# A change to a kernel

A Trainium2 kernel in Tile. Each change is traced through the code before it is run; then its result is given, and at the end why.

## The inputs

From the reference program:

~~~python
D_MODEL = 1024
BATCH = 1
SEQ = 512
DEPTH = 2
HEAD_DIM = 64
BLOCK = 128
LRU_WIDTH = D_MODEL // 2
LRU_BLOCKS = 8
LRU_BLOCK = LRU_WIDTH // LRU_BLOCKS
CONV_WIDTH = 4
LRU_C = 8.0
FOX_HEADS = (D_MODEL // 2) // HEAD_DIM
DIL_HEADS = (D_MODEL // 2) // HEAD_DIM
DIL_PATTERN = ((128, 1), (512, 4), (2048, 16))
SWA_Q_HEADS = (D_MODEL // 2) // HEAD_DIM
SWA_KV_HEADS = 2
SWA_WINDOW = 128
MEM_LEN = 256
XA_HEADS = 4
XA_HEAD_DIM = D_MODEL // XA_HEADS
D_FF = 4 * D_MODEL
ROPE_THETA = 10000.0
EPS = 1e-6
N_EVEN = (DEPTH + 1) // 2
N_ODD = DEPTH // 2
FOX_W = FOX_HEADS * HEAD_DIM
DIL_W = DIL_HEADS * HEAD_DIM
SWA_QW = SWA_Q_HEADS * HEAD_DIM
SWA_KW = SWA_KV_HEADS * HEAD_DIM
AB_IN = 2 * LRU_WIDTH + 3 * FOX_W + FOX_HEADS
AB_MIX = LRU_WIDTH + FOX_W
CD_IN = 3 * DIL_W + SWA_QW + 2 * SWA_KW
CD_MIX = DIL_W + SWA_QW
N_A_LAYERS = (DEPTH + 1) // 2
N_B_LAYERS = DEPTH - N_A_LAYERS
GDN_HEADS = 8
GDN_HEAD_DIM = 128
GDN_WIDTH = GDN_HEADS * GDN_HEAD_DIM
GDN_CONV = 4
def setup_inputs(seed=0):
    out = dict(first_inputs(seed))
    for name, value in second_inputs(seed + 1).items():
        if name != "x":
            out[name + "_2"] = value
    return out
def setup_inputs(seed=0):
    import zlib
    import numpy as np
    out = dict(_drawn_inputs(seed))
    spreads = {}
    factors = {'lru_b_a': 6.303,
     'lru_b_i': 4.944,
     'cd_norm': 2.838,
     'cd_sink': 8.0,
     'xa_norm': 5.18,
     'xa_mem_norm': 3.857,
     'gdn_norm_w_2': 8.0,
     'cmp_k_pos_2': 8.0,
     'cmp_k_w1_2': 3.69,
     'cmp_k_w2_2': 3.899,
     'cmp_v_pos_2': 6.273,
     'ln_mix_g_2': 3.076,
     'ln_mix_b_2': 3.234,
     'ln_ffn_g_2': 3.741,
     'ln_ffn_b_2': 3.547,
     'moe_b_grp_2': 8.0,
     'moe_b_rt_2': 8.0}
    for name, (base, spread) in spreads.items():
        noise = np.random.default_rng([zlib.crc32(name.encode()), seed]).standard_normal(out[name].shape)
        drawn = base * np.exp(spread * noise) if base else spread * noise
        out[name] = jnp.asarray(drawn.astype(out[name].dtype))
    for name, factor in factors.items():
        out[name] = (out[name] * factor).astype(out[name].dtype)
    return out
~~~

## The kernel

This version passes the check below. Parts that the changes do not touch are left out, as marked.

~~~python
import math
from contextlib import ExitStack
import numpy as np
import concourse.bass as bass
import concourse.tile as tile
from concourse import mybir
F32 = mybir.dt.float32
F32R = mybir.dt.float32r
I32 = mybir.dt.int32
AF = mybir.ActivationFunctionType
OP = mybir.AluOpType
AX = mybir.AxisListType
BUFS = {"t": 6, "x": 16, "h": 4, "y": 10, "P": 3, "PT": 3, "bc": 2, "ws": 4, "wh": 3, "wl": 3}
BANKS = {"lin": 2, "pt": 1, "s": 3, "o": 2}
S = 512
D = 1024
NT = 4
EPS = 1e-6
BIG = 1e30
ORDER = (0, 1, 4, 5, 8, 9, 12, 13, 2, 6, 10, 14, 3, 7, 11, 15)
ALPHA = 4.0 ** 0.25
CAP = 128
def rd(ap):
    return ap.bitcast(F32)
class Kern:
    def __init__(self, ctx, tc, A, O, dbg=()):
        self.tc, self.nc, self.A, self.O, self.dbg = tc, tc.nc, A, O, dbg
# ... lines 28 to 32 left out
        self.ps = pool("psum", bufs=1, space=bass.MemoryType.PSUM)
        self.dp = pool("scratch", bufs=1, space=bass.MemoryType.DRAM)
        self.uid = 0
    def t(self, name="t", dt=F32, tag="t", cols=S):
        self.uid += 1
        return self.ap.tile([128, cols], dt, tag=tag, name=f"{name}_{self.uid}", bufs=BUFS[tag])
    def T(self, name="T", tag="y", dt=F32):
        return self.t(name, dt, tag, 1024)
# ... lines 41 to 45 left out
    def tiles(self, name, n, tag="y"):
        out = []
        for _ in range(n // 2):
            out += self.pair(name, tag)
        return out
    def small(self, shape, name="s", dt=F32, tag=None, bufs=4):
        self.uid += 1
        n = int(np.prod(shape[1:]))
        if tag is None:
            tag, bufs = f"s{n}", 8 if n <= 2 else bufs
        return self.sp.tile(list(shape), dt, tag=tag, name=f"{name}_{self.uid}", bufs=bufs)
    def psum(self, tag):
        self.uid += 1
        return self.ps.tile([128, 512], F32, tag=tag, name=f"{tag}_{self.uid}", bufs=BANKS[tag])
# ... lines 60 to 84 left out
        (eng or self.nc.vector).tensor_tensor(l, src, rd(h), op=OP.subtract)
# ... lines 86 to 91 left out
        x = self.wp.tile([128, 1024], F32, tag="ws", name=f"raw_{self.uid}", bufs=BUFS["ws"])[:src.shape[0], :src.shape[1]]
# ... lines 93 to 98 left out
        ws = new("ws", F32)
        wh, wl = (self.T("w", tag, F32R)[:, :kp * cols] for _ in range(2)) if tag else (new("wh", F32R), new("wl", F32R))
        nc.sync.dma_start(ws, src)
        nc.scalar.activation(wh, ws, AF.Copy)
        nc.vector.tensor_tensor(wl, ws, rd(wh), op=OP.subtract)
# ... lines 104 to 119 left out
    def lin_f(self, w, chunks, xs, evac, N=S, cols=128):
# ... lines 121 to 125 left out
    def lin_t(self, w, chunks, xs, evac, cols=256, N=S):
# ... lines 127 to 130 left out
    def lin_1(self, ws, t, xs, evac, cols=256):
# ... lines 132 to 135 left out
    def lin_s(self, name, cols, xs, evac, put):
# ... lines 137 to 139 left out
        pt = self.psum("pt")
# ... lines 141 to 143 left out
    def rms_prep(self, hT, gcol, N=S, scaled=True):
        nc = self.nc
        xs, acc, done = [], None, []
# ... lines 147 to 153 left out
        for k in range(len(hT)):
            sq = self.t("sq")[:, :N]
# ... lines 156 to 240 left out
    def pv(self, o, P, nk, vs):
        nc = self.nc
        nb = nk // 128
        pt = self.psum("o")
# ... lines 245 to 257 left out
    def pair_out(self, ob, ys):
        pt = self.psum("o")
# ... lines 260 to 263 left out
    def out_f(self, name, off, ys, halves=(0, 1), chunks=range(8)):
# ... lines 265 to 274 left out
        self.ident = self.const("c_ident")
# ... lines 276 to 286 left out
    def ab(self):
        nc, A = self.nc, self.A
        V = VCOL
        vec = self.vec
        xs, rms = self.rms_prep(self.hT, V["ab_norm"])
# ... lines 292 to 327 left out
        at = self.small((128, 32), "at", F32R, tag="at", bufs=1)
        nc.vector.tensor_tensor(at.rearrange("p (q h) -> p q h", q=NT), i4[:, :, 0:8], i4[:, :, 8:16], op=OP.add)
        ys, parts = [None] * 8, [None] * 4
# ... lines 331 to 427 left out
        xs, rms = self.rms_prep(self.hT, V["cd_norm"])
# ... lines 429 to 448 left out
        ys = [self.pair("y", "y", F32R) for _ in range(4)]
# ... lines 450 to 513 left out
    def mem_prep(self):
        self.mem_load()
        rms = self.rms_prep(self.memT, 0, 256, scaled=False)[1]
        def put():
            r, bc = rms()
# ... lines 519 to 525 left out
        xs = []
# ... lines 527 to 545 left out
    def xa(self, l):
        nc, V = self.nc, VCOL
        xs, rms = self.rms_prep(self.hT, V["xa_norm"] + 8 * l)
# ... lines 549 to 562 left out
        ys = []
        for hp in range(2):
            PT = [[self.T("PT", "x", F32R).rearrange("p (b s) -> p b s", b=2) for _ in range(2)] for _ in range(2)]
            for qb in range(NT):
# ... lines 567 to 575 left out
                for i in range(2):
                    nc.scalar.activation(P[:, i * 256:(i + 1) * 256], p[:, i * 256:(i + 1) * 256], AF.Exp,
                                         bias=mn[:, i:i + 1], scale=-1.0, accum_out=den[:, i:i + 1])
# ... lines 579 to 581 left out
                pt = self.psum("o")
# ... lines 583 to 599 left out
        xs, rms = self.rms_prep(self.hT, V["mlp_norm"] + 8 * l)
# ... lines 601 to 616 left out
    def first(self):
# ... lines 618 to 627 left out
        cs = self.tconst("c_rope")
# ... lines 629 to 653 left out
    def gdn(self):
        nc, xs = self.nc, self.xs
# ... lines 656 to 667 left out
        f3 = lambda x: x.rearrange("p (t h) -> p t h", t=NT)
# ... lines 669 to 730 left out
        ys = self.ys = [self.rpair("gy") for _ in range(8)]
# ... lines 732 to 749 left out
    def gdn_group(self, grp):
        nc, xs, wv, lvl = self.nc, self.xs, self.gconv, self.lvl
# ... lines 752 to 757 left out
        def conv_silu(p, tile_no, s):
# ... lines 759 to 764 left out
            nc.scalar.activation(th, y, AF.Tanh, scale=0.5)
            nc.vector.scalar_tensor_tensor(s, th, 1.0, y, op0=OP.add, op1=OP.mult)
        def tok_major(s):
            p = self.psum("pt")
            for n in range(NT):
                nc.tensor.transpose(p[:, n * 128:(n + 1) * 128], s[:, n * 128:(n + 1) * 128], self.ident)
            return n3(p)
        KQ = [self.T("KQ", "x").rearrange("p (k s) -> p k s", k=2) for _ in range(2)]
        ktok, vtok = u4(self.T("ktok", "x")), u4(self.T("vtok", "x"))
        ss = self.small((128, 16), "ss", tag="gA", bufs=3)
        def ev_kq(part):
            def ev(i, p):
# ... lines 777 to 783 left out
                for n in range(NT):
                    c = part * 8 + 2 * n + i
                    nc.scalar.activation(jk[:, n * 128:(n + 1) * 128], p[:, n], AF.Square, scale=0.5, accum_out=ss[:, c:c + 1])
            return ev
        def ev_v(i, p):
# ... lines 789 to 792 left out
            nc.vector.tensor_tensor(vtok[:, :, i], tok_major(s), b.to_broadcast([128, NT, 128]), op=OP.mult)
# ... lines 794 to 804 left out
        s1, s2, eg, bias = (self.small((128, 8), n, tag=f"gs{n}", bufs=3) for n in ("s1", "s2", "eg", "bias"))
        nc.vector.tensor_tensor(g16(bias), g16(lr[:, :8]), mine(self.gc), op=OP.subtract)
# ... lines 807 to 811 left out
        for k in range(2):
            nc.tensor.transpose(pr[:8, k * 128:(k + 1) * 128], rho[:, k * 8:(k + 1) * 8], self.ident)
        self.split(pr[:8, :256], rows[:8], rows[32:40])
        B_, Q_ = self.T("B"), self.T("Q")
        B, Q = u4(B_), u4(Q_)
        for n in range(NT):
            cs = slice(n * 128, (n + 1) * 128)
            pe, pk = self.psum("s"), self.psum("s")
            e4 = lambda x: x.rearrange("p (i k c) -> p i k c", i=2, k=2)
            E = self.t("E", tag="bc")
            for i in range(2):
                u = 2 * n + i
                nc.tensor.matmul(pe[:, i * 256:(i + 1) * 256], self.identr, self.gmask, start=True, stop=False)
                nc.tensor.matmul(pe[:, i * 256:(i + 1) * 256], self.gsel[:, u:u + 1].to_broadcast([128, 128]), rows, start=False, stop=True)
                nc.scalar.activation(E[:, i * 256:(i + 1) * 256], pe[:, i * 256:(i + 1) * 256], AF.Exp, bias=col(bias, n, i))
                nc.tensor.matmul(pk[:, i * 256:(i + 1) * 256], KQ[i][:, 0, cs], KQ[i][:, :, cs], start=True, stop=True)
# ... lines 828 to 830 left out
        X, Y = self.T("X"), self.T("Y")
# ... lines 832 to 844 left out
        for b in (2, 4, 8):
# ... lines 846 to 848 left out
            def product(o, io, x, ix, y, iy):
                blocks, sq = [[34 * b, nb]], [[16, b], [1, b]]
                if b == 2:
# ... lines 852 to 856 left out
                    nc.vector.tensor_tensor(quart(o, *io, blocks + sq), *pr, op=OP.add)
                else:
# ... lines 859 to 862 left out
                    nc.vector.tensor_reduce(quart(o, *io, blocks + sq), pr, axis=AX.X, op=OP.add)
# ... lines 864 to 867 left out
        for hf in range(2):
            p = self.psum("s")
            for j in range(4):
                nc.tensor.transpose(p[:, j * 128:(j + 1) * 128], ublk(X, 4 * hf + j), self.ident)
            self.copy(Y[:, hf * S:(hf + 1) * S], p)
        for li, b in enumerate((16, 32, 64)):
# ... lines 874 to 876 left out
            Z = self.T("Z")
            pz = self.psum("s")
            if b == 64:
# ... lines 880 to 882 left out
                nc.scalar.activation(zs, pz[64:], AF.Copy)
# ... lines 884 to 895 left out
            nc.vector.tensor_tensor(zv, pzv, mk[:, None].to_broadcast([128, 8, q, b]), op=OP.mult)
# ... lines 897 to 906 left out
        ot = self.T("ot", "h")
        ss = self.small((128, 8), "oss", tag="gss", bufs=4)
        Sp = None
        for n in range(NT):
            cs = slice(n * 128, (n + 1) * 128)
            r = self.t("r")
            if n:
                pa = self.psum("o")
                for i in range(2):
                    nc.tensor.matmul(pa[:, i * 128:(i + 1) * 128], KQ[i][:, 0, cs], Sp[:, i * 128:(i + 1) * 128], start=True, stop=True)
                for i in range(2):
                    nc.tensor.matmul(pa[:, 256 + i * 128:256 + (i + 1) * 128], KQ[i][:, 1, cs], Sp[:, i * 128:(i + 1) * 128], start=True, stop=True)
# ... lines 919 to 922 left out
                for i in range(2):
                    nc.scalar.activation(o1[:, i * 128:(i + 1) * 128], pa[:, 256 + i * 128:384 + i * 128], AF.Copy, scale=col(eg, n, i))
# ... lines 925 to 929 left out
            nc.scalar.activation(vn[:, :256], pv[:, :256], AF.Copy)
            i2 = lambda x: x.rearrange("p (i c) -> p i c", i=2)
            nc.vector.tensor_tensor(i2(vn[:, 256:]), i2(pv[:, :256]), s2[:, 2 * n:2 * n + 2, None].to_broadcast([128, 2, 128]), op=OP.mult)
            for i in range(2):
                nc.tensor.matmul(pv[:, 256 + i * 128:384 + i * 128], Q[:, n, i], vn[:, i * 128:(i + 1) * 128], start=True, stop=True)
            if n < NT - 1:
                p2 = self.psum("o")
                Sn = self.t("S")
                for i in range(2):
                    nc.tensor.matmul(p2[:, i * 128:(i + 1) * 128], ktok[:, n, i], vn[:, 256 + i * 128:384 + i * 128], start=True, stop=True)
                for i in range(2):
                    sl = slice(i * 128, (i + 1) * 128)
# ... lines 942 to 950 left out
            for i in range(2):
                jk = self.small((128, 128), "jk", tag="dg", bufs=2)
                nc.scalar.activation(jk, oc[:, i * 128:(i + 1) * 128], AF.Square, accum_out=ss[:, 2 * n + i:2 * n + i + 1])
# ... lines 954 to 957 left out
    def out_moe(self, wname, ys, layer, out=None):
        nc = self.nc
        z = [self.T("z", "y" if layer == 0 else "h") for _ in range(NT)]
# ... lines 961 to 967 left out
        def ev(c, t, p, first=True, last=True):
            cs = slice(c * 256, (c + 1) * 256)
            if first:
                nc.vector.scalar_tensor_tensor(z[t][:, cs], z[t][:, cs], ALPHA, p, op0=OP.mult, op1=OP.add)
            else:
                nc.vector.tensor_tensor(z[t][:, cs], p, z[t][:, cs], op=OP.add)
            if last:
                nc.vector.bn_stats(st[:, t, 6 * c:6 * c + 6], z[t][:, cs])
        w, rb, wsum = self.router(layer)
        cut = layer == 1
# ... lines 978 to 987 left out
        G, Bv = self.big_row("ln_mix_g", layer), self.big_row("ln_mix_b", layer)
        for x in (G, Bv):
            nc.scalar.activation(x, x, AF.Copy, scale=ALPHA)
        lg = self.small((128, NT, 20), "lg", tag="m_lg", bufs=1)
        Rs = []
        def logits(t, hf):
            p, pl = self.psum("o"), self.psum("pt")
            for j in range(4):
                nc.tensor.transpose(p[:, j * 128:(j + 1) * 128], z[t][:, (4 * hf + j) * 128:(4 * hf + j + 1) * 128], self.ident)
# ... lines 997 to 1000 left out
            if hf == 0:
                nc.vector.tensor_copy(lg[:, t], pl[:, :20])
            else:
                nc.vector.tensor_tensor(lg[:, t], pl[:, :20], lg[:, t], op=OP.add)
        def stats(t):
            mv, v, m = self.small((128, 2), "mv"), self.small((128, 1), "var"), self.small((128, 1), "nm", tag="nm")
# ... lines 1007 to 1011 left out
        def norm(t, r, m):
            nc.scalar.activation(z[t], z[t], AF.Identity, bias=m, scale=r)
            x = self.small((128, 20), "lb")
            nc.vector.scalar_tensor_tensor(x, wsum, m, rb, op0=OP.mult, op1=OP.add)
            nc.vector.scalar_tensor_tensor(lg[:, t], lg[:, t], r, x, op0=OP.mult, op1=OP.add)
        def parts(t):
            h, l = (self.T(n, "x", F32R) for n in ("Rh", "Rl"))
# ... lines 1019 to 1027 stand in the diff
            if t < NT:
                for c, ws in zip((2, 3), late):
                    self.lin_1(ws, t, ys, lambda p: ev(c, t, p, not cut))
            if 0 < t <= NT:
# ... lines 1032 to 1065 stand in the diff
            r = self.rsqrt(v, 1)
            R, n = Rs[t], 2 if t == NT - 1 else 1
            for i in range(n):
                c = slice(i * D // n, (i + 1) * D // n)
                nc.vector.scalar_tensor_tensor(R[:, c], R[:, c], r, Bv[:, c], op0=OP.mult, op1=OP.add)
                nc.sync.dma_start((self.rdram if out is None else out)[t * 128:(t + 1) * 128, c], R[:, c])
            if out is None:
                self.dump("d_g0b", R, lambda o: o[t * 128:(t + 1) * 128])
                v = lambda x: x.rearrange("p (k s) -> p k s", k=2)[:, :, t * 128:(t + 1) * 128]
                for q in range(4):
                    p = self.psum("o")[:, :256]
                    for j in range(2):
                        nc.tensor.transpose(p[:, j * 128:(j + 1) * 128], R[:, (2 * q + j) * 128:(2 * q + j + 1) * 128], self.ident)
# ... lines 1079 to 1086 left out
    def moe_setup(self):
        nc = self.nc
        self.yd = [self.dp.tile([2049, D], F32, tag=f"yd{i}", name=f"yd{i}") for i in range(2)]
        z = self.t("zero")
        nc.vector.memset(z[:2], 0.0)
        for yd in self.yd:
            nc.sync.dma_start(yd[:1].rearrange("r (c d) -> (r c) d", c=2), z[:2])
    def router(self, layer):
        nc, V = self.nc, VCOL
        w, rb = (self.cp.tile([128, n], F32, tag=f"rt{n}", name=f"rt{n}_{layer}") for n in (160, 20))
        w = w.rearrange("p (k c) -> p k c", k=8)
        nc.sync.dma_start(w, self.A["moe_rw"][layer].rearrange("p (k c) -> p k c", k=8))
        nc.sync.dma_start(rb, self.A["moe_rb"][layer:layer + 1].to_broadcast([128, 20]))
        g, b = (self.vec[:, V[n] + 8 * layer:V[n] + 8 * layer + 8] for n in ("ln_g", "ln_b"))
        x, y = self.small((128, 2, 20), "rsum", tag="rsum", bufs=1), self.t("rw")[:, :160].rearrange("p (k c) -> p k c", k=8)
        for i, v in enumerate((b, g)):
            d = w if i else y
            nc.vector.tensor_tensor(d, w, v[:, :, None].to_broadcast([128, 8, 20]), op=OP.mult)
            nc.vector.tensor_reduce(x[:, i], d.rearrange("p k c -> p c k"), axis=AX.X, op=OP.add)
        p = self.psum("pt")
        nc.tensor.matmul(p[:, :40], self.ones, x.rearrange("p i c -> p (i c)"), start=True, stop=True)
        nc.vector.tensor_tensor(rb, rb, p[:, :20], op=OP.add)
# ... lines 1109 to 1115 stand in the diff
        sm = lambda n, name: self.small((128, NT) + n, name, tag=f"m_{name}", bufs=1)
        def first_max(p, name, n):
            m, e, f = (self.small((128, k), name + i, tag=f"m_{name}{i}", bufs=1) for k, i in ((n, "m"), (4 * n, "e"), (n, "f")))
            over = lambda x: x[:, :, None].to_broadcast([128, n, 4])
            wcb = wc[:, None, :].to_broadcast([128, n, 4])
            e = e.rearrange("p (n j) -> p n j", j=4)
            nc.vector.tensor_reduce(m, p, axis=AX.X, op=OP.max)
            ALU(e, p, over(m), OP.is_equal)
            ALU(e, e, wcb, OP.mult)
            nc.vector.tensor_reduce(f, e, axis=AX.X, op=OP.max)
            ALU(e, over(f), wcb, OP.is_equal)
            return m, e
        N5 = 5 * NT
        rows, t5 = lg.rearrange("p t (g j) -> p (t g) j", j=4), lambda x: x.rearrange("p (t g) j -> p t g j", t=NT)
# ... lines 1130 to 1134 left out
        og4 = og[:, :, :, None].to_broadcast([128, NT, 4, 4])
        A = [t5(x)[:, :, 1:] for x in (o1, o2)]
        M = self.small((128, 64), "M", F32R, tag="m_M", bufs=1)
        M4 = M.rearrange("p (t g j) -> p t g j", t=NT, g=4)
        ALU(M4, A[0], A[1], OP.add)
        ALU(M4, rd(M4), og4, OP.mult)
        pk, pn = self.psum("pt"), self.psum("o")
        nc.tensor.matmul(pk[:, :64], self.mtri, M, start=True, stop=False)
        for t in range(1, NT):
            nc.tensor.matmul(pk[:, 16 * t:64], self.onesr, M[:, :64 - 16 * t], start=False, stop=t == NT - 1)
# ... lines 1145 to 1150 stand in the diff
        mxf, mxi = self.small((128, 1), "mxf"), self.cp.tile([128, 1], I32, tag="mxi", name=f"mxi{layer}")
        nc.vector.tensor_reduce(mxf, pn[:, :16], axis=AX.X, op=OP.max)
        nc.vector.tensor_copy(mxi, mxf)
        w1, wt = sm((), "w1"), sm((2,), "wt")
        for x in A:
            ALU(x, x, og4, OP.mult)
        m1, m2 = (x.rearrange("p (t g) -> p t g", t=NT) for x in (m1, m2))
        x = sm((4,), "md")
        ALU(x, m2[:, :, 1:], m1[:, :, 1:], OP.subtract)
        ALU(x, x, og, OP.mult)
        nc.vector.tensor_reduce(w1, x, axis=AX.X, op=OP.add)
        ge = sm((4,), "md")
        ALU(ge, lg[:, :, 0:4], m1[:, :, 0:1].to_broadcast([128, NT, 4]), OP.subtract)
        nc.scalar.activation(ge, ge, AF.Exp)
        gs = sm((), "gs")
        nc.vector.tensor_reduce(gs, ge, axis=AX.X, op=OP.add)
        nc.scalar.activation(w1, w1, AF.Exp)
        nc.vector.scalar_tensor_tensor(gs, w1, 1.0, gs, op0=OP.add, op1=OP.mult)
        nc.vector.reciprocal(wt[:, :, 0], gs)
# ... lines 1170 to 1189 stand in the diff
        lf, x = self.small((128, N5), "lf", tag="m_e1f", bufs=1)[:, :16], sm((16,), "ix")
        ALU(first, M4, wcb, OP.mult)
        nc.vector.tensor_reduce(lf, first, axis=AX.X, op=OP.max)
        ALU(first, lf[:, :, None].to_broadcast([128, 16, 4]), wcb, OP.is_equal)
        ALU(x.rearrange("p t (g j) -> p t g j", g=4), first.rearrange("p (t g) j -> p t g j", t=NT), A[1], OP.mult)
        nc.vector.tensor_reduce(gs, x, axis=AX.X, op=OP.add)
        ALU(w1, wt[:, :, 1], wt[:, :, 0], OP.subtract)
        ALU(w1, w1, gs, OP.mult)
        ALU(wts[0], wt[:, :, 0], w1, OP.add)
        ALU(wts[1], wt[:, :, 1], w1, OP.subtract)
# ... lines 1200 to 1240 stand in the diff
        for x in ps:
# ... lines 1242 to 1250 stand in the diff
            nc.vector.tensor_tensor(x, A[c], w, op=OP.mult)
        nc.vector.tensor_tensor(ge, ge, th[:, :64].rearrange("p (t e) -> p t e", t=NT), op=OP.add)
        fit = th[:, 64:128].rearrange("p (t e) -> p t e", t=NT)
        nc.vector.tensor_tensor(fit, ge, fits, op=OP.mult)
        nc.vector.tensor_tensor(ge, ge, fit, op=OP.subtract)
        for k in range(8):
            p, ks = ps[k % 2], slice(k * 128, (k + 1) * 128)
            for t in range(NT):
                nc.vector.tensor_tensor(th[:, :128], rd(Rs[t][0][:, ks]), rd(Rs[t][1][:, ks]), op=OP.add)
                nc.tensor.transpose(p[:, t * 128:(t + 1) * 128], th[:, :128], self.ident)
            nc.vector.tensor_scalar(xs[k], p, *self.gain(layer, k), op0=OP.mult, op1=OP.add)
        load = lambda src: nc.sync.dma_start(wf.rearrange("p (k c) -> p k c", k=src.shape[1]), src)
        for e in range(16):
            w = self.A["moe_wgu"][layer * 16 + e].rearrange("p (k c) -> p k c", k=8)
            for f in range(2):
                for i in range(2):
                    for k in range(8):
                        if k % 4 == 0:
                            load(w[:, k:k + 4, i * 256 + f * 128:i * 256 + (f + 1) * 128])
                        nc.tensor.matmul(ps[i], wf[:, k % 4 * 128:(k % 4 + 1) * 128], xs[k], start=k == 0, stop=k == 7)
                nc.scalar.activation(th, ps[0], AF.Tanh, scale=0.5)
                nc.vector.scalar_tensor_tensor(s, th, 1.0, ps[0], op0=OP.add, op1=OP.mult)
                nc.vector.scalar_tensor_tensor(hs[f], s, 0.5, ps[1], op0=OP.mult, op1=OP.mult)
            wd = self.A["moe_wd"][layer * 16 + e].rearrange("p (k c) -> p k c", k=2)
            for q in range(4):
                cs = slice(q * 256, (q + 1) * 256)
                load(wd[:, :, cs])
                for t in range(NT):
                    p = ps[t % 2][:, :256]
                    for k in range(2):
                        nc.tensor.matmul(p, hs[k][:, t * 128:(t + 1) * 128], wf[:, k * 256:(k + 1) * 256], start=k == 0, stop=k == 1)
# ... lines 1282 to 1313 stand in the diff
        for k, w in self.wap("moe_wgu", 8, 512)(layer * 16 + ORDER[i]):
            self.mm3(pg, tuple(a[:, i % 2] for a in xT[k]), w, k == 0, k == 7)
        h = self.t("eh")
        nc.scalar.activation(h[:, :256], pg[:, :256], AF.Tanh, scale=0.5)
        nc.vector.scalar_tensor_tensor(h[:, :256], h[:, :256], 1.0, pg[:, :256], op0=OP.add, op1=OP.mult)
        nc.vector.scalar_tensor_tensor(h[:, 256:], h[:, :256], 0.5, pg[:, 256:], op0=OP.mult, op1=OP.mult)
        return h
    def expert_down(self, layer, i, h, yd):
        nc = self.nc
        pt = self.psum("pt")
        for j in range(2):
            nc.tensor.transpose(pt[:, j * 128:(j + 1) * 128], h[:, 256 + j * 128:256 + (j + 1) * 128], self.ident)
        hs = self.t("ehs", F32R)
        self.split(pt[:, :256], hs[:, :256], hs[:, 256:])
        ps = [self.psum("lin") for _ in range(2)]
        for k, (wh, wl) in self.wap("moe_wd", 2, 1024)(layer * 16 + ORDER[i]):
            hk = hs[:, k * 128:(k + 1) * 128], hs[:, 256 + k * 128:256 + (k + 1) * 128]
            for hf in range(2):
                cs = slice(hf * S, (hf + 1) * S)
                self.mm3(ps[hf], hk, (wh[:, cs], wl[:, cs]), k == 0, k == 1)
        if yd is None:
            y = [self.T("y", "x", F32R) for _ in range(2)]
            for hf in range(2):
                self.split(ps[hf], *(a[:, hf * S:(hf + 1) * S] for a in y))
            return y
        for hf, tag in enumerate(("P", "PT")):
            y = self.t("ey", tag=tag)
            nc.scalar.activation(y, ps[hf], AF.Copy)
            nc.sync.dma_start(yd[1 + i * CAP:1 + (i + 1) * CAP, hf * S:(hf + 1) * S], y)
    def strips_rows(self):
# ... lines 1344 to 1349 left out
        oh = self.T("oh", dt=F32R)
        nc.scalar.activation(oh[:64, :640], ohf, AF.Copy)
        p = self.psum("s")
        nc.tensor.matmul(p[:16, :256], tr, oh[:64, :256], start=True, stop=True)
# ... lines 1354 to 1360 left out
        for k in range(17):
            o = 256 + 127 + 16 * (10 - k) - 31
            nc.tensor.matmul(p[:, k * 16:(k + 1) * 16], oh[:64, o:o + 128], tr, start=True, stop=True)
        self.cm = self.const("c_cmask")
        CB_ = self.T("CB")[:, :896]
        CB = CB_.rearrange("p (h i) -> p h i", h=16)
        nc.vector.tensor_scalar(CB[:, :, 31:], p[:, 0:1, None].to_broadcast([128, 16, 25]), 0.0, BIG, op0=OP.mult, op1=OP.add)
        nc.vector.scalar_tensor_tensor(CB[:, :, 14:31], p[:, :272].rearrange("p (k h) -> p h k", h=16), -1.0,
                                       self.cm[:, None, 56:73].to_broadcast([128, 16, 17]), op0=OP.mult, op1=OP.add)
        nc.vector.tensor_copy(CB[:, :, 0:14], CB[:, :, 14:15].to_broadcast([128, 16, 14]))
        self.cbd = self.dp.tile([128, 896], F32, tag="cbd", name="cbd")
        nc.sync.dma_start(self.cbd, CB_)
    def strips_skew(self, i):
        r = self.rvd[4 * i:4 * i + 4]
        self.nc.sync.dma_start(self.skew[i].rearrange("h q c -> q h c"), r[None].to_broadcast([128, 4, 384]))
    def strips_load(self):
        nc = self.nc
        st = [self.T("strip") for _ in range(4)]
# ... lines 1379 to 1383 left out
        CB = self.T("CB")[:, :896]
        nc.sync.dma_start(CB, self.cbd)
        self.CB = CB.rearrange("p (h i) -> p h i", h=16)
    def nsa(self):
        nc, xs = self.nc, self.xs
# ... lines 1389 to 1394 left out
        XC = [self.T("XC", "x").rearrange("p (g s) -> p g s", g=4) for _ in range(2)]
# ... lines 1396 to 1406 left out
        self.lin_s("nsa_wg", 48, xs, lambda o, p: nc.scalar.activation(o, p, AF.Sigmoid),
                   lambda t, p: nc.scalar.activation(gt[:, NT - 1 - t], p, AF.Copy))
        gt4 = gt.rearrange("p t (h b) -> p t h b", b=3)
        K = [None] * 2
        ys = [self.pair("ny", "y", F32R) for _ in range(4)]
# ... lines 1412 to 1418 left out
        def proj_q(c):
            def ev(n, p):
                qp[c] = self.q_parts(p, scale=-0.125)
# ... lines 1422 to 1425 left out
        def compressed(c):
# ... lines 1427 to 1430 left out
            for i in range(NT):
                qs = slice((NT - 1 - i) * 128, (NT - i) * 128)
# ... lines 1433 to 1440 left out
            nc.gpsimd.tensor_tensor(L8[:, :, :31], L8[:, :, :31], mn[:, :, None].to_broadcast([128, 8, 31]), op=OP.subtract)
            nc.scalar.activation(L8[:, :, :31], L8[:, :, :31], AF.Exp, scale=-1.0)
# ... lines 1443 to 1448 left out
        def compressed_out(c, L, r, acc):
            pt = self.psum("o")
            for i in range(2):
                nc.tensor.transpose(pt[:, i * 128:(i + 1) * 128], L[:, i * 128:(i + 1) * 128], self.ident)
            PT = self.t("PTc", tag="PT")[:, :256]
            self.copy(PT, pt[:, :256])
            o = self.psum("pt")
# ... lines 1456 to 1459 left out
        def branch(c, br, acc):
            mn, den = self.small((128, 8), "mn"), self.small((128, 8), "den")
            o = self.psum("pt")
            for j in range(8):
                qb, e = NT - 1 - j // 2, j % 2
                g, nk, qs = c // 4 * 2 + e, (qb + 1) * 128, slice(qb * 128, (qb + 1) * 128)
                P = self.probs(self.qk(qp[c], *K[c // 4][br], e, qs, slice(0, nk)), nk,
# ... lines 1467 to 1475 left out
        for c in range(8):
            acc = self.t("acc", tag="bc")
# ... lines 1478 to 1485 left out
            if c >= 4:
                ys.append(self.rpair("ny"))
            self.pair_out(acc, ys[c])
        self.dump_ys("d_ny", ys)
        self.ys = ys
    def gated(self, acc, o, r, first, last=False):
# ... lines 1492 to 1494 left out
        if last:
            for j in range(8):
                sl = slice(j * 64, (j + 1) * 64)
                nc.vector.scalar_tensor_tensor(acc[:, sl], o[:, sl], r[:, j:j + 1], acc[:, sl], op0=OP.mult, op1=OP.add)
            return
        nc.vector.tensor_tensor(h8(d), h8(o), r[:, :, None].to_broadcast([128, 8, 64]), op=OP.mult)
        if not first:
            nc.gpsimd.tensor_tensor(acc, acc, d, op=OP.add)
    def compress_pos(self):
        nc = self.nc
        self.cpos = []
        for nm in ("k", "v"):
            small = self.const(f"cmp_{nm}_small")
            pb = self.cp.tile([128, 1], F32, tag=f"pb{nm}", name=f"pb{nm}")
            x = self.t("pw")[:, :128]
            for i in range(2):
                w1 = self.raw(self.A[f"cmp_{nm}_w1"][:, i * 1024:(i + 1) * 1024])
                for j in range(8):
                    m, wj = 8 * i + j, w1[:, j * 128:(j + 1) * 128]
# ... lines 1514 to 1517 left out
            pp = self.psum("pt")
            nc.tensor.matmul(pp[:, 0:1], x, self.ones[:, 0:1], start=True, stop=True)
            nc.scalar.activation(pb, pp[:, 0:1], AF.Copy)
            self.cpos.append((small, pb))
    def compress(self, XC):
        nc = self.nc
        kc = self.T("kc", dt=F32R)[:, :256].rearrange("p (g n) -> p g n", g=4)
        BD_ = self.t("BD")
        BD = BD_.rearrange("p (two c) -> p two c", two=2)
        for which, nm in enumerate(("k", "v")):
            w1 = [self.T("w1", "h") for _ in range(2)]
            for m in range(2):
                nc.sync.dma_start(w1[m], self.A[f"cmp_{nm}_w1"][:, m * 1024:(m + 1) * 1024])
            w1m = lambda m: w1[m // 8][:, (m % 8) * 128:(m % 8 + 1) * 128]
# ... lines 1532 to 1535 left out
            ph = self.psum("pt")[:, :124].rearrange("p (g n) -> p g n", g=4)
# ... lines 1537 to 1539 left out
            nc.scalar.activation(hid, y, AF.Tanh, scale=0.5)
            nc.vector.scalar_tensor_tensor(hid, hid, 1.0, y, op0=OP.add, op1=OP.mult)
            nc.vector.tensor_scalar(hid, hid, 0.5, None, op0=OP.mult)
            po = self.psum("pt")
# ... lines 1544 to 1546 left out
            else:
                nc.vector.memset(BD_, 0.0)
                for g in range(4):
                    rep = self.t("rep")[:, :128]
                    nc.vector.tensor_copy(rep.rearrange("p (j n) -> p j n", j=4), h4[:, g:g + 1].to_broadcast([128, 4, 32]))
                    nc.tensor.matmul(po[:, g * 64:(g + 1) * 64], rep, small[:, 16:80], start=True, stop=True)
                    for j in range(2):
                        rows = slice(j * 64 + g % 2 * 32, j * 64 + g % 2 * 32 + 32)
                        nc.vector.tensor_copy(BD[rows, j, g * 64:(g + 1) * 64], po[rows, g * 64:(g + 1) * 64])
        return kc, BD
    def second(self, out):
# ... lines 1558 to 1562 left out
        self.nc.scalar.activation(self.onesr, self.ones, AF.Copy)
# ... lines 1564 to 1569 left out
        self.xs, rms = self.rms_prep(self.hT, g0)
# ... lines 1571 to 1598 left out
    out, at = {}, 0
# ... lines 1600 to 1608 left out
def layout(I):
    f = np.float32
    A = {}
# ... lines 1612 to 1657 left out
    mult = (dist <= 128).astype(int) + (dist % 4 == 0) + (dist % 16 == 0)
# ... lines 1659 to 1674 left out
        A[n] = I[n + "_2"]
# ... lines 1676 to 1688 left out
    for n in "kv":
        A[f"cmp_{n}_w1"] = I[f"cmp_{n}_w1_2"].reshape(16, 128, 128).transpose(1, 0, 2).reshape(128, 2048)
        pos = I[f"cmp_{n}_pos_2"].reshape(16, 128).T
# ... lines 1692 to 1698 left out
    lv = []
# ... lines 1700 to 1713 left out
def build(tc, A, O, dbg=()):
# ... lines 1715 to 1723 left out
    A = {n[3:]: nc.dram_tensor(n, a.shape, mybir.dt.from_np(a.dtype), kind="ExternalInput").ap() for n, a in arrays.items()}
# ... lines 1725 to 1729 left out
~~~

## The check

Each version is built for the chip and then run in the instruction-level simulator with its race detector on. The run must end, and the outputs must be finite and agree with the reference within bounds. A version can fail by a data race, a semaphore race, a deadlock, NaN or inf, wrong values, a read of memory that it has not written, or a refusal by the build. The simulator fills memory that was never written with NaN and refuses most reads of bytes that still belong to an earlier tile. Tile gives a tile its slot at its first write; tiles of one tag take their slots in the order in which the code first writes them, while other ready work may be reordered; a deadlock over slots is found when the kernel is built. The race detector takes semaphore waits and drains, with what follows from them, as order. Queue order serves between TensorE's matmuls and transposes, except in the row-tile case below; on another engine it does not order a compute instruction's write after an earlier compute instruction's read, whatever the distance. It also counts as data races, when nothing orders them, two engines on one PSUM bank and 32-partition quadrant, reads included; two matmuls from different row tiles of one tiling mode into one bank and quadrant; and two Pool instructions in which different Q7 cores both read or both write the same 16 partitions, the cores being counted from each operand's start partition. A wait on an engine's compute instruction covers its earlier compute instructions. Most reads of SBUF or PSUM bytes last written under another tensor's name are refused, padding included.

## Change 1, to the kernel above

~~~diff
--- before.py
+++ after.py
@@ -1019,9 +1019,6 @@
             nc.scalar.activation(h, z[t], AF.Copy)
             nc.vector.tensor_tensor(l, z[t], rd(h), op=OP.subtract)
             Rs.append((h, l))
-        def rescale(t):
-            nc.gpsimd.tensor_tensor(z[t], z[t], G, op=OP.mult)
-            nc.gpsimd.tensor_tensor(z[t], z[t], Bv, op=OP.add)
         for t in range(NT):
             logits(t, 0)
         for t in range(NT + 2):
@@ -1032,34 +1029,31 @@
                 rm = stats(t - 1)
                 logits(t - 1, 1)
                 norm(t - 1, *rm)
-            if t > 1:
+            if 1 < t < 4:
                 parts(t - 2)
-        last = self.moe(layer, lg, Rs, z, rescale)
+        last = self.moe(layer, lg, Rs, z, (G, Bv), lambda: [parts(t) for t in (2, 3)])
         self.ln_out(z, layer, out, *last)
-    def ln_out(self, z, layer, out, yg, w, y, ohT, w15):
+    def ln_out(self, z, layer, out, y, ohT, w):
         nc = self.nc
         G, Bv = self.big_row("ln_ffn_g", layer, "x"), self.big_row("ln_ffn_b", layer, "x")
-        for t in range(NT):
-            for c in range(2):
-                p, cs = self.psum("s" if (2 * t + c) % 5 < 3 else "o"), slice(c * S, (c + 1) * S)
-                for i in range(2):
-                    nc.tensor.matmul(p, ohT[:, t * 128:(t + 1) * 128], y[i][:, cs], start=i == 0, stop=i == 1)
-                nc.vector.scalar_tensor_tensor(z[t][:, cs], p, w15[:, t:t + 1], z[t][:, cs], op0=OP.mult, op1=OP.add)
         if out is None:
             H, L = ([self.T(n, "x", F32R) for _ in range(4)] for n in ("hx", "lx"))
             self.xs = [tuple(x[k // 2][:, k % 2 * S:(k % 2 + 1) * S] for x in (H, L)) for k in range(8)]
         Rs = [None] * NT
         def add(t):
-            m, v, sq = self.small((128, 1), "nm", tag="lm"), self.small((128, 1), "nv", tag="lv"), yg[t]
-            nc.vector.scalar_tensor_tensor(z[t], yg[t], w[:, t:t + 1], z[t], op0=OP.mult, op1=OP.add, accum_out=m)
-            nc.vector.tensor_scalar(m, m, -1.0 / D, None, op0=OP.mult)
+            m, v, sq = self.small((128, 2), "nm", tag="lm"), self.small((128, 1), "nv", tag="lv"), self.T("sq", "x")
+            for c in range(2):
+                p, cs = self.psum("s" if (2 * t + c) % 5 < 3 else "o"), slice(c * S, (c + 1) * S)
+                for e in range(2):
+                    for i in range(2):
+                        nc.tensor.matmul(p, ohT[e][:, t * 128:(t + 1) * 128], y[e][i][:, cs], start=e + i == 0, stop=e + i == 2)
+                nc.vector.scalar_tensor_tensor(z[t][:, cs], p, w[:, t:t + 1], z[t][:, cs], op0=OP.mult, op1=OP.add,
+                                               accum_out=m[:, c:c + 1])
+            nc.vector.tensor_scalar(m[:, 0:1], m[:, 0:1], m[:, 1:2], -1.0 / D, op0=OP.add, op1=OP.mult)
+            m = m[:, 0:1]
             nc.scalar.activation(sq, z[t], AF.Square, bias=m, accum_out=v)
             Rs[t] = self.T("R", "h" if layer == 0 else "y")
-            if t < NT - 1:
-                nc.scalar.activation(Rs[t], z[t], AF.Identity, bias=m)
-                nc.gpsimd.tensor_tensor(Rs[t], Rs[t], G, op=OP.mult)
-            else:
-                nc.vector.scalar_tensor_tensor(Rs[t], z[t], m, G, op0=OP.add, op1=OP.mult)
+            nc.vector.scalar_tensor_tensor(Rs[t], z[t], m, G, op0=OP.add, op1=OP.mult)
             return v
         def norm(t, v):
             nc.vector.tensor_scalar(v, v, 1.0 / D, 1e-5, op0=OP.mult, op1=OP.add)
@@ -1109,7 +1103,10 @@
         cs = self.cp.tile([128, 20], F32, tag="rts", name=f"rts_{layer}")
         nc.vector.tensor_copy(cs, p[:, 20:40])
         return w, rb, cs
-    def moe(self, layer, lg, Rs, z, rescale):
+    def rescale(self, x, gain):
+        for g, op in zip(gain, (OP.mult, OP.add)):
+            self.nc.vector.tensor_tensor(x, x, g, op=op)
+    def moe(self, layer, lg, Rs, z, gain, parts):
         nc = self.nc
         ALU = lambda o, a, b, op: nc.vector.tensor_tensor(o, a, b, op=op)
         ebase, wc, iota = self.mc[:, 0:16], self.mc[:, 16:20], self.mc[:, 20:148]
@@ -1145,6 +1142,7 @@
         for t in range(NT):
             nc.tensor.matmul(pn[:, :16], self.onesr, M[:, 16 * t:16 * t + 16], start=t == 0, stop=t == NT - 1)
         M = rd(M)
+        parts()
         pos = self.small((128, 64), "pos", tag="m_pos", bufs=1)
         nc.vector.scalar_tensor_tensor(pos, pk[:, :64], 1.0, M, op0=OP.add, op1=OP.mult)
         pos3 = pos.rearrange("p (t e) -> p t e", t=NT)
@@ -1170,20 +1168,20 @@
         ALU(wt[:, :, 1], wt[:, :, 0], w1, OP.mult)
         fits = sm((16,), "over")
         nc.vector.tensor_scalar(fits, pos3, float(CAP), None, op0=OP.is_le)
-        for t in range(NT):
-            rescale(t)
-        space = self.all_space()
+        oh = self.one_hot(0, pos3, iota, "h" if layer == 0 else "y")
+        begun = [self.gather(Rs, oh, r) for r in range(2)]
+        space = self.all_space("h" if layer == 0 else "y")
         mx = nc.values_load(mxi[0:1, 0:1], min_val=0, max_val=S)
         with self.tc.If(mx > CAP):
-            self.overflow(layer, A, wt, fits, Rs, z, space)
+            self.overflow(layer, A, wt, fits, Rs, z, gain, space)
         if layer == 0:
             self.strips_load()
         yd = self.yd[layer]
-        xT, oh = self.dispatch(layer, 0, Rs, pos3, iota, "h" if layer == 0 else "y")
+        xT = self.dispatch(layer, Rs, oh, begun)
         row, idx, wts = sm((16,), "row"), [], [sm((), "wl"), sm((), "wh")]
         ALU(row, pos3, ebase[:, None, :].to_broadcast([128, NT, 16]), OP.add)
         ALU(row, row, fits, OP.mult)
-        nc.vector.memset(row[:, :, ORDER[15]:ORDER[15] + 1], 0.0)
+        nc.vector.memset(row[:, :, ORDER[14]:ORDER[15] + 1:4], 0.0)
         first = self.small((128, N5, 4), "first", tag="m_el", bufs=1)[:, :16]
         M4, f3 = M.rearrange("p (n j) -> p n j", j=4), first.rearrange("p (t g) j -> p t (g j)", t=NT)
         wcb = wc[:, None, :].to_broadcast([128, 16, 4])
@@ -1200,41 +1198,53 @@
         for c in range(2):
             if c:
                 ALU(first, M4, first, OP.subtract)
-                w15 = sm((), "w1")
-                ALU(w15, wts[1], f3[:, :, ORDER[15]], OP.mult)
+                wlast = sm((), "w1")
+                ALU(wlast, f3[:, :, ORDER[14]], f3[:, :, ORDER[15]], OP.add)
+                ALU(wlast, wts[1], wlast, OP.mult)
             x, f = sm((16,), "ix"), sm((), "if")
             ii = self.small((128, NT), "ii", I32, tag=f"ii{c}", bufs=1)
             ALU(x, f3, row, OP.mult)
             nc.vector.tensor_reduce(f, x, axis=AX.X, op=OP.add)
             nc.vector.tensor_copy(ii, f)
             idx.append(ii)
+        def add(ys, w, t):
+            for c in (slice(0, S), slice(S, D)):
+                nc.vector.scalar_tensor_tensor(z[t][:, c], ys[t][:, c], w[:, t:t + 1], z[t][:, c], op0=OP.mult, op1=OP.add)
         for i in range(0, 16, 2):
             h = [self.expert_up(layer, i + j, xT) for j in range(2)]
+            if i == 14:
+                break
             self.expert_down(layer, i, h[0], yd)
-            if i < 14:
-                xT, oh = self.dispatch(layer, i + 2, Rs, pos3, iota, "h" if layer == 0 else "y")
-                self.expert_down(layer, i + 1, h[1], yd)
+            oh = self.one_hot(i + 2, pos3, iota, "h" if layer == 0 else "y")
+            xT = self.dispatch(layer, Rs, oh)
+            self.expert_down(layer, i + 1, h[1], yd)
+            if i in (4, 6, 8, 10):
+                self.rescale(z[i // 2 - 2], gain)
             if i == 12:
                 ys = [self.collect(yd[:1 + 12 * CAP], idx[0], t) for t in range(NT)]
-                p, ohT = self.psum("pt"), self.t("oT", F32R)
+                yg = [self.collect(yd[:1 + 14 * CAP], idx[1], t) for t in range(NT)]
+                ohT = []
+                for e in range(2):
+                    p = self.psum("pt")
+                    for t in range(NT):
+                        nc.tensor.transpose(p[:, t * 128:(t + 1) * 128], rd(oh[:, t, e]), self.ident)
+                    ohT.append(self.t("oT", F32R, "bc"))
+                    nc.scalar.activation(ohT[e], p, AF.Copy)
                 for t in range(NT):
-                    nc.tensor.transpose(p[:, t * 128:(t + 1) * 128], rd(oh[:, t, 1]), self.ident)
-                nc.scalar.activation(ohT, p, AF.Copy)
-        y = self.expert_down(layer, 15, h[1], None)
-        yg = [self.collect(yd[:1 + 15 * CAP], idx[1], t) for t in range(NT)]
+                    add(ys, wts[0], t)
+        y = [self.expert_down(layer, 14 + e, h[e], None) for e in range(2)]
         for t in range(NT):
-            for c in (slice(0, S), slice(S, D)):
-                nc.vector.scalar_tensor_tensor(z[t][:, c], ys[t][:, c], wts[0][:, t:t + 1], z[t][:, c], op0=OP.mult, op1=OP.add)
-        return yg, wts[1], y, ohT, w15
+            add(yg, wts[1], t)
+        return y, ohT, wlast
     def collect(self, yd, idx, t):
         y = self.T("yg", "x")
         self.nc.gpsimd.indirect_dma_start(out=y, out_offset=None, in_=yd[:],
                                           in_offset=bass.IndirectOffsetOnAxis(ap=idx[:, t:t + 1], axis=0),
                                           bounds_check=yd.shape[0] - 1, oob_is_err=False)
         return y
-    def all_space(self):
-        xs, f = self.tiles("ovx", 8), self.tiles("ov", 4)
-        wf, ps = self.t("ovw"), [self.psum(k) for k in ("s", "o")]
+    def all_space(self, tag):
+        xs, f = self.tiles("ovx", 8), self.tiles("ov", 4, tag)
+        wf, ps = self.t("ovw"), [self.psum(k) for k in ("s", "pt")]
         ge = self.small((128, NT, 16), "ovg", tag="m_ix", bufs=1)
         for x in (*xs[::2], *f[::2], wf):
             self.nc.gpsimd.memset(x[:, 0:2], 0.0)
@@ -1242,9 +1252,13 @@
             self.nc.vector.memset(x[:, 0:2], 0.0)
         self.nc.gpsimd.memset(ge, 0.0)
         return xs, f, wf, ps, ge
-    def overflow(self, layer, A, wt, fits, Rs, z, space):
+    def overflow(self, layer, A, wt, fits, Rs, z, gain, space):
         nc = self.nc
         xs, (th, s, *hs), wf, ps, ge = space
+        for x in z:
+            self.rescale(x, gain)
+        for x, c in zip(gain, (1.0, 0.0)):
+            nc.vector.memset(x, c)
         g4 = ge.rearrange("p t (g j) -> p t g j", g=4)
         for c, x in enumerate((g4, th[:, :64].rearrange("p (t g j) -> p t g j", t=NT, g=4))):
             w = wt[:, :, c:c + 1, None].to_broadcast([128, NT, 4, 4])
@@ -1282,32 +1296,37 @@
                     nc.vector.scalar_tensor_tensor(z[t][:, cs], p, ge[:, t, e:e + 1], z[t][:, cs], op0=OP.mult, op1=OP.add)
     def gain(self, layer, k):
         return [self.vec[:, VCOL[n] + 8 * layer + k:VCOL[n] + 8 * layer + k + 1] for n in ("ln_g", "ln_b")]
-    def dispatch(self, layer, i, Rs, pos, iota, otag):
-        nc = self.nc
+    def one_hot(self, i, pos, iota, otag):
         a, b = ORDER[i:i + 2]
         oh = self.T("oh", otag, F32R).rearrange("p (t e s) -> p t e s", t=NT, e=2)
         for t in range(NT):
-            nc.vector.tensor_tensor(oh[:, t], iota[:, None, :].to_broadcast([128, 2, 128]),
-                                    pos[:, t, a:b + 1:b - a, None].to_broadcast([128, 2, 128]), op=OP.is_equal)
+            self.nc.vector.tensor_tensor(oh[:, t], iota[:, None, :].to_broadcast([128, 2, 128]),
+                                         pos[:, t, a:b + 1:b - a, None].to_broadcast([128, 2, 128]), op=OP.is_equal)
+        return oh
+    def gather(self, Rs, oh, r):
+        p = self.psum("o")
+        for j in range(2):
+            fs = slice((2 * r + j) * 128, (2 * r + j + 1) * 128)
+            for t in range(NT):
+                for i in range(2):
+                    self.nc.tensor.matmul(p[:, j * 256:(j + 1) * 256], Rs[t][i][:, fs], oh[:, t],
+                                          start=t + i == 0, stop=t == NT - 1 and i == 1)
+        return p
+    def dispatch(self, layer, Rs, oh, begun=()):
         out = []
         for q in range(2):
             H, L = (self.T(n, "x", F32R) for n in ("exh", "exl"))
             for r in range(2):
-                p = self.psum("o")
-                for j in range(2):
-                    f = 4 * q + 2 * r + j
-                    for t in range(NT):
-                        for i in range(2):
-                            nc.tensor.matmul(p[:, j * 256:(j + 1) * 256], Rs[t][i][:, f * 128:(f + 1) * 128], oh[:, t],
-                                             start=t + i == 0, stop=t == NT - 1 and i == 1)
+                k = 2 * q + r
+                p = begun[k] if k < len(begun) else self.gather(Rs, oh, k)
                 y, sl = self.t("ex"), slice(r * S, (r + 1) * S)
                 for j in range(2):
-                    g, b = self.gain(layer, 4 * q + 2 * r + j)
+                    g, b = self.gain(layer, 2 * k + j)
                     c = slice(j * 256, (j + 1) * 256)
-                    nc.scalar.activation(y[:, c], p[:, c], AF.Identity, scale=g, bias=b)
+                    self.nc.scalar.activation(y[:, c], p[:, c], AF.Identity, scale=g, bias=b)
                 self.split(y, H[:, sl], L[:, sl])
             out += [tuple(x.rearrange("p (f e s) -> p f e s", f=4, e=2)[:, f] for x in (H, L)) for f in range(4)]
-        return out, oh
+        return out
     def expert_up(self, layer, i, xT):
         nc = self.nc
         pg = self.psum("s")
~~~

### Trace

1. The hunks, in order.
 - `out_moe`: the Pool `rescale` is gone. `parts(t - 2)` runs only for t=2,3, and a lambda makes parts 2 and 3 later.
 - `ln_out`: the one-hot matmuls move into `add` and cover two experts. `m` becomes (128,2), `sq` is a new "x" tile, and R is computed on VectorE for every t.
 - `moe`: a new `rescale` method, `parts()` after the `pn` matmuls, and early `one_hot` plus two `gather` PSUM tiles ("o") before the `If`.
 - `row` is cleared at two experts, `wlast` replaces `w15`, z is rescaled inside the expert loop, `ys`/`yg` are collected at i=12, and two `ohT` tiles use tag "bc".
 - `all_space`: `f` moves to tag "h"/"y", and the second PSUM tile moves from "o" to "pt".
 - `overflow`: rescales z, then sets G to 1 and Bv to 0.
 - `dispatch` is split into `one_hot`, `gather` and `dispatch`.

2. Parts. `for t in range(NT + 2)` gives t=0..5. t=2 and t=3 make parts 0 and 1, and t=4 runs `norm(3)`. `parts()` in `moe` then appends 2 and 3, so `Rs` has four entries in order before the first `gather`. Is z already rescaled when split? The first rescale is in `overflow` or at i=4, both later in code, and Tile orders those writes after the reads. Closed.

3. Rescale count. With overflow skipped, `if i in (4, 6, 8, 10)` gives `i // 2 - 2` = 0, 1, 2, 3, so each z is scaled once. With overflow taken, all four z are scaled first, then `memset(x, c)` makes G=1 and Bv=0, and the later rescales compute z·1+0. The expert sums added inside `overflow` keep their value. Both paths match the old arithmetic. `add(ys, ...)` at i=12 follows z[3] at i=10.

4. Expert indices. `ORDER[14]`=11 and `ORDER[15]`=15. `row[:, :, 11:16:4]` is elements 11 and 15, shape [128,4,2]. A token with a second choice there gets row value 0, whose yd row `moe_setup` zeroes.
 - The experts at positions 12..15 are 3, 7, 11, 15, each the last of its group. They can be only the later choice if `first` picks the lower member, as the retained limit `1 + 12 * CAP` already assumes.
 - `idx[1]` reaches at most position 13: 13·128+128=1792, equal to `yd.shape[0] - 1` for a slice of 1793 rows. `expert_down(13)` precedes both collects, and rows 1..1792 are all written in 128-row blocks.
 - `wlast` is taken after `ALU(first, M4, first, OP.subtract)`, so f3 is the second-choice mask. Its sum over 11 and 15 times `wts[1]` is right, since a token has one second choice. An overflowing token has position above 128, and its `oh` row is all zero.
 - `wlast` shares tag m_w1 (one slot) with `w1`, whose last read is `ALU(wts[1], wt[:, :, 1], w1, ...)`, earlier.

5. Final accumulation. `start=e + i == 0` holds only at (0,0), and `stop=e + i == 2` only at (1,1). The middle two, both with sum 1, accumulate. `y[e][i]` are F32R halves and `ohT[e]` is slots by tokens, made from `oh[:, t, e]` of `one_hot(14)`. The `oh` name at i=12 is rebound before the transposes. Each scalar_tensor_tensor has one PSUM input, p, which the Trainium skill's page "PSUM — Partial Sum Buffer" allows (at most one tensor input from PSUM). The two accumulator columns are combined as (m0 + m1)·(-1/D), the old negative mean. Pointer plus immediate scalars, all fp32 in SBUF, are legal.

6. PSUM. "o" has two banks. `pn` takes one, and the two `begun` tiles take both once `mxf` has read `pn`. Does anything need "o" before `begun` is drained? `all_space` takes "s" and "pt", and `overflow` uses `ps` only. `pk` ("pt") is read by `pos` earlier, so that bank frees. `dispatch` reads `begun[0]` and `begun[1]` by ACT before the gathers for k=2,3. For k=0,1 the columns `(2 * r + j) * 128` equal the old f. In the transposes, "pt" has one bank: the ACT copy of e=0 frees it for e=1. No cycle.

7. Slots of "y" (10). The default tag of `big_row` is left out; `ln_out` passes "x" explicitly, and layer 1 already fills all four "h" slots with z. Taking "y" as the heavier case:
 - Layer 0 at `all_space`: z 4, G and Bv 2, ovx 4, total 10. The `ys` inputs were last read by `lin_1` at t=3.
 - Layer 1: G, Bv 2, oh 1, ovx 4, ov 2, total 9.
 - Suspicion: is `strips_load` in layer 0 a deadlock? z 4 + G, Bv 2 + strip 4 + CB 1 = 11. The fifth new tile must wait for G or Bv. Their last use is the rescale at i=10, which needs z and DVE and comes after the conditional. Between there and layer 0's end the printed code first-writes no "y" tile: `oh` is "h", collects are "x", R is "h". CB is next read in `nsa`. So CB's load is delayed until i=10, and other ready work passes it. Lines 1379-1383 are left out; on the printed lines this is delay, not a cycle.

8. Slots of "h" (4). Layer 0: oh 1 + ov 2 = 3; a later `oh` takes the fourth or a freed one. R in `ln_out` takes four after `oh` is transposed. Layer 1 holds z in "h" and puts oh and ov in "y".

9. Slots of "x" (16). In the loop: Rs 8, xT 4, and the next xT 4 after the old one is read, at most 16. At i=12, after `dispatch` for 14, Rs are dead: xT 4 + ys 4 + yg 4 = 12, then y 4 = 16, and xT dies after `expert_up(15)`. In `ln_out` layer 0: y 4, G, Bv 2, H/L 8 = 14, leaving two slots for the short-lived `sq`. ys and yg are dead after the `add` calls, which wait on no "x" slot. Closed.

10. "bc" and "t". Two "bc" slots hold `ohT[0]` and `ohT[1]` through `ln_out`; the printed expert and `ln_out` code asks for no other "bc". In "t", the two `eh` tiles survive the `break`, and with two `ehs` make 4 of 6. No tag is added; `lm` grows from 4 to 8 bytes of data in each of four buffers.

11. The conditional. `overflow` now writes G and Bv, tiles already filled by DMA and ACT, and z. Its scratch is claimed by the memsets before the `If`, so no slot is first taken inside. `th, s, *hs` unpacks four views from two "h" or "y" tiles, 512 columns each as before. `parts`, `gain` and `add` shadow no needed name: `self.gain` and `self.rescale` go through self.

12. Engines. The removed Pool tensor ops become DVE tensor_tensor on whole z tiles, both inputs starting at partition 0, so the quadrant hazard on the Trainium skill's page "VectorE: DVE Perf Modes" does not arise. Tile supplies the waits between consecutive DVE ops on one z.

13. Weighing. No certain fault was found. The riskiest new access is the CB strip load against the longer-lived G and Bv; it closes at `self.rescale(z[i // 2 - 2], gain)` at i=10, which depends on none of the strip or CB tiles. Remaining doubt lies in left-out lines (`big_row`, `strips_load`, the tail of `ln_out`). The forecast is a pass.

Verdict before the run: it passes the check (chance of passing: 86 in 100).

### Result

The version passed the check. It also gave the right result on a Trainium2 chip.

## Why change 1 passed

A near version deadlocked:

~~~text
DeadlockException: Deadlock detected!
Tile ov_2543_16655 (needed by I-16665, InstMemset from kernel.py::1250) is waiting for a slot of tag 'y' of pool 'acts' (bufs=10); all of that tag's slots are held by ln_mix_b_2448_16127, ln_mix_g_2447_16125, ovx_2539_16651, ovx_2540_16652, ovx_2541_16653, ovx_2542_16654, z_2419_15837, z_2420_15838, z_2421_15839, z_2422_15840.
Tile ix_2569_18417 (needed by I-18421, InstTensorTensor from kernel.py::1111) is waiting for a slot of tag 'm_ix' of pool 'small' (bufs=1); all of that tag's slots are held by ovg_2548_16660.
[cut]
~~~

From that version to this one:

~~~diff
--- before.py
+++ after.py
@@ -1171,5 +1171,5 @@
         oh = self.one_hot(0, pos3, iota, "h" if layer == 0 else "y")
         begun = [self.gather(Rs, oh, r) for r in range(2)]
-        space = self.all_space()
+        space = self.all_space("h" if layer == 0 else "y")
         mx = nc.values_load(mxi[0:1, 0:1], min_val=0, max_val=S)
         with self.tc.If(mx > CAP):
@@ -1243,6 +1243,6 @@
                                           bounds_check=yd.shape[0] - 1, oob_is_err=False)
         return y
-    def all_space(self):
-        xs, f = self.tiles("ovx", 8), self.tiles("ov", 4)
+    def all_space(self, tag):
+        xs, f = self.tiles("ovx", 8), self.tiles("ov", 4, tag)
         wf, ps = self.t("ovw"), [self.psum(k) for k in ("s", "pt")]
         ge = self.small((128, NT, 16), "ovg", tag="m_ix", bufs=1)
~~~

Tag 'y' has 10 slots. The old code ran `rescale(t)` for all four z before `all_space`, so `ln_mix_g` and `ln_mix_b` were finished, and z 4, ovx 4 and ov 2 made 10. The change moves the rescale to `if i in (4, 6, 8, 10)`, behind the conditional, and `overflow` also writes both gains. They now stay live across `all_space`: 4 + 2 + 4 + 2 = 12. `self.tiles("ov", 4, tag)`, called with "h" in layer 0, puts the two ov tiles elsewhere: 'y' holds 10, and 'h' holds `oh` and two ov.

The near version lacks that argument. Its message lists z 4, ovx 4, `ln_mix_g` and `ln_mix_b` as holders, while the memset of an ov tile waits. The holders cannot finish: `overflow` needs the ov tiles, and the remaining rescales come after it. The wait on 'm_ix' is likely a consequence, since `ovg` is held for the same `overflow`. In layer 1, z is in "h", so 'y' takes gains 2, `oh` 1, ovx 4 and ov 2, which is 9. The deciding rule, that a first write waits for a free slot of its tag, comes from the check's text and the message.

The trace in hindsight. Step 7 decided it: its layer 0 count, 4 + 2 + 4 = 10, is exactly the message's list of holders, and step 8 places the two ov tiles in 'h'. It never says that ov in 'y' would give 12, and step 13 ranks the CB load as the riskiest place instead.

Step 12 is false in "The removed Pool tensor ops become DVE tensor_tensor on whole z tiles": the Pool multiply of `Rs[t]` by G in `ln_out` became a `scalar_tensor_tensor` that writes `Rs[t]`.

Step 7 rested on left-out lines of `big_row` and `strips_load`. The message shows the gains in 'y', and the pass settles that the late CB load closes no cycle.

To carry over. When a change moves the last use of a tile past a point where scratch of the same tag is claimed, add up that tag's live tiles at that point for each layer, and check whether the holders' last uses depend on the waiting tile.
